# One step of a hybrid convolution and sparse-attention transformer layer

A Trainium2 kernel in raw Bass, and a series of changes to it. Each change is traced through the code, then its result is given.

The kernel runs a feed-forward block, a mixing block (convolution branch plus attention over selected keys), an output projection and a second feed-forward block on 64 sample and 512 prompt tokens. Weights stream through two slots: the sync engine loads `w_raw`, the scalar engine writes `w_hi`, `split_lo` writes `w_lo`, and the tensor engine multiplies hi and lo parts into PSUM pairs called ping (half 0) and pong (half 1). The vector engine finds the top-k threshold by a 31-step bit search, reduces gathered keys into `G`, and masks grouped value sums into `mz`. Every ordering between engines is a hand-counted semaphore, and some of them get a start value from `dve.sem_inc` so that the first waits pass.

## The inputs

The reference program's inputs, by name, type and shape:

~~~text
x_prompt: float32 [1, 512, 1024]
x_sample: float32 [8, 8, 1024]
cache_k: float32 [1, 320, 128, 8, 64]
cache_v: float32 [1, 320, 128, 8, 64]
cache_idx_k: float32 [1, 320, 128, 32]
state_conv: float32 [1, 8, 30, 512]
page_table: int32 [8, 32]
g_ffn1: float32 [1, 1024]
w_ffn1_in: float32 [1, 1024, 5632]
w_ffn1_out: float32 [1, 2816, 1024]
g_mix: float32 [1, 1024]
w_in: float32 [1, 1024, 4904]
g_q: float32 [1, 64]
g_k: float32 [1, 64]
w_dw: float32 [1, 31, 512]
b_dw: float32 [1, 512]
g_cln: float32 [1, 512]
b_cln: float32 [1, 512]
w_cout: float32 [1, 512, 1024]
w_aout: float32 [1, 512, 1024]
w_o: float32 [1, 1024, 1024]
g_ffn2: float32 [1, 1024]
w_ffn2_in: float32 [1, 1024, 5632]
w_ffn2_out: float32 [1, 2816, 1024]
~~~

## The kernel

This version passes the check below. Parts that the changes do not touch are left out, as marked.

~~~python
from contextlib import ExitStack
import numpy as np
import concourse.bass as bass
from concourse import mybir
ALU = mybir.AluOpType
ACT = mybir.ActivationFunctionType
AX = mybir.AxisListType
F32 = mybir.dt.float32
F32R = mybir.dt.float32r
BF16 = mybir.dt.bfloat16
I32 = mybir.dt.int32
P = 128
D = 1024
SEQ, NSEQ, NEW = 512, 8, 8
NS = NSEQ * NEW
NT = NS + SEQ
HALF = NT // 2
KD = D // P
FF = 2816
KF = FF // P
H, HD = 8, 64
DA = H * HD
KA = DA // P
IH, ID = 8, 32
CW = 31
DC = 512
KC = DC // P
PAGE, NPAGE, NPHYS = 128, 32, 320
PAST = PAGE * NPAGE
TOPK_S, TOPK_P = 256, 128
WIDTH = PAST // 2 + NS
TB = 5
EPS = 1e-6
IDX_SCALE = (IH * ID) ** -0.5
BARRED = -1e38
TAKEN = -3e38
OFF = -1e30
P_IN = 2 * DC + 3 * DA + IH * ID + ID + IH + 2 * D
COL_A, COL_B = 0, DC
COL_Q, COL_K, COL_V = 2 * DC, 2 * DC + DA, 2 * DC + 2 * DA
COL_I = 2 * DC + 3 * DA
NI = IH * ID + ID + IH
COL_GC = COL_I + NI
COL_GA = COL_GC + D
def block_cols(tb):
    return (0, P) if tb == 0 else (NS + P * (tb - 1), NS + P * tb)
def constants():
    c = {}
    p = np.arange(P)
    c["ident"] = np.eye(P, dtype=np.float32)
    pos = np.zeros((P, TB), np.float32)
    pos[:, 0] = np.where(p < NS, PAST + p % NEW, p - NS)
    for tb in range(1, TB):
        pos[:, tb] = P * (tb - 1) + p
    for name, d in (("rope", HD), ("ropei", ID)):
        half = d // 2
        inv = np.float32(10000.0) ** (-np.arange(half, dtype=np.float32) * np.float32(2.0 / d))
        ang = (pos[:, :, None] * inv.astype(np.float32)[None, None, :]).astype(np.float32)
        c[name] = np.concatenate([np.cos(ang), np.sin(ang)], axis=-1).astype(np.float32)
    r_k4, r_q = p // 64, p % 64 // 8
    m = np.zeros((P, NSEQ, P), np.float32)
    for s in range(NSEQ):
        m[:, s, :] = (r_k4[:, None] == p[None, :] // 64) & (p[None, :] % 64 // 8 == s) & (r_q[:, None] == p[None, :] % 8)
    c["spread"] = m
    c["pair"] = (p[:, None] % 64 == p[None, :] % 64).astype(np.float32)
    c["first"] = ((p[:, None] < 64) & (p[None, :] == p[:, None] + 64)).astype(np.float32)
    t = np.arange(NS)
    c["newmask"] = np.where((t[:, None] // NEW == t[None, :] // NEW) & (t[None, :] <= t[:, None]), 0.0, BARRED).astype(np.float32)
    c["causal"] = np.where(p[None, :] <= p[:, None], 0.0, BARRED).astype(np.float32)
    c["digit"] = np.broadcast_to(np.arange(16, dtype=np.float32)[None, :, None], (P, 16, 8)).copy()
    c["slotno"] = np.broadcast_to(np.arange(TOPK_S, dtype=np.float32), (NS, TOPK_S)).copy()
    c["headmask"] = (p[:, None] % 8 == np.arange(DA)[None, :] // HD).astype(np.float32)
    c["qsel"] = (p[:, None] // 8 == np.arange(16)[None, :]).astype(np.float32)
    c["ownq"] = np.broadcast_to((p[:, None] % 8 == np.arange(8)[None, :])[:, None, :], (P, 32, 8)).astype(np.float32).copy()
    c["pcol"] = p[:, None].astype(np.float32)
    return c
def hybrid_step(nc, inp, con, out):
    ctx = ExitStack()
    with ctx:
        base0 = 16512
        used = {}
        def place(off, items):
            res = []
            for name, shape, dt in items:
                size = int(np.prod(shape[1:])) * (2 if dt == BF16 else 4)
                size = (size + 31) // 32 * 32
                assert off + size <= 229344, (name, off, size)
                res.append(nc.alloc_sbuf_tensor_at(name, list(shape), dt, offset=off))
                used[name] = (off, size)
                off += size
            return res, off
        (xT, h_hi, h_lo, w_raw, w_hi, w_lo, rstd, ident, ones, g1c, gmc, g2c, causal, ptile), arena = place(base0, [
            ("xT", (P, KD, NT), F32), ("h_hi", (P, KD, NT), F32R), ("h_lo", (P, KD, NT), F32R),
            ("w_raw", (P, 2, 1024), F32), ("w_hi", (P, 2, 1024), F32R), ("w_lo", (P, 2, 1024), F32R),
            ("rstd", (P, NT), F32), ("ident", (P, P), F32), ("ones", (P, P), F32),
            ("g1c", (P, KD), F32), ("gmc", (P, KD), F32), ("g2c", (P, KD), F32), ("causal", (P, P), F32),
            ("ptile", (P, 2), I32)])
        (small, ismall, wconv, bconv, gcln, bcln, gqb, gkb, slotbias, nb, slotidx, wv), arena = place(arena, [
# ... lines 99 to 101 left out
        (a_hi, a_lo, silu_g, prod_t), _ = place(arena, [
            ("a_hi", (P, KF, NT), F32R), ("a_lo", (P, KF, NT), F32R), ("silu_g", (P, 2, NT), F32), ("prod_t", (P, 2, NT), F32)])
        (sq, hf, xnat), _ = place(arena, [("sq", (P, KD, NT), F32), ("hf", (P, 2, NT), F32), ("xnat", (P, TB, D), F32)])
        (vn, qT, kT, iT, wisc, S, attT, idxT), m1 = place(arena, [
            ("vn", (P, TB, DA), F32), ("qT", (P, KA, NT), F32), ("kT", (P, KA, NT), F32), ("iT", (P, 3, NT), F32),
# ... lines 107 to 142 left out
        (m_hi, m_lo, sg1, sg2), _ = place(m2, [
            ("m_hi", (P, KD, NT), F32R), ("m_lo", (P, KD, NT), F32R), ("sg1", (P, 2, NT), F32), ("sg2", (P, 2, NT), F32)])
        (mc,), _ = place(used["kT"][0], [("mc", (P, 2, NT), F32)])
        assert e_ <= used["attT"][0] + used["attT"][1]
        (ropet, ropei), _ = place(lookups, [("ropet", (P, TB, HD), F32), ("ropei", (P, TB, ID), F32)])
        ps = ctx.enter_context(nc.psum_tensor("ps", [P, 8, 512], F32))
        q_dram = nc.dram_tensor("q_scratch", (NS, DA), F32, kind="Internal").ap()
        wi_dram = nc.dram_tensor("wi_scratch", (NS, IH), F32, kind="Internal").ap()
        idx_dram = nc.dram_tensor("idx_scratch", (16, 8, NSEQ, 16), F32, kind="Internal").ap()
        sems = {}
        def S_(name):
            if name not in sems:
                sems[name] = ctx.enter_context(nc.semaphore(name))
            return sems[name]
        block = ctx.enter_context(nc.Block())
        U_FFN = KD // 4 * 2 * (FF // 256) + 4 * 6
        U1, UA = 0, U_FFN
        UB = UA + 16
        UM = UB + 8
        UO = UM + 24
        U2 = UO + 8
        C_FFN = 11 + 2
        def pair_ps(half, m):
            return ps[:, 4 * half + 2 * m:4 * half + 2 * m + 2, 0:HALF]
        def halves(ap):
            return ap.rearrange("p (h n) -> p h n", h=2)
        win_v = inp["w_in"].rearrange("o (k p) n -> p (o k) n", p=P)
        @block.sync
        def _(sp):
            def load(u, src, slot, n):
                sp.wait_ge(S_("lo_ready"), u + 1)
                sp.sem_inc(S_("load_turn"), 1)
                dst = w_raw[:, slot, 0:n]
                sp.dma_start(dst.rearrange("p (k n) -> p k n", k=src.shape[1]), src).then_inc(S_(f"raw{slot}"), 16)
            def ffn(u0, w1, w2):
                v1 = w1.rearrange("o (k p) n -> p (o k) n", p=P)
                v2 = w2.rearrange("o (k p) n -> p (o k) n", p=P)
                with sp.Fori(0, FF // 256) as i:
                    for j in range(4):
                        load(u0 + 4 * i + j, v1[:, 4 * (j % 2):4 * (j % 2) + 4, bass.ds(i * 256 + (j // 2) * FF, 256)], j % 2, 1024)
                with sp.Fori(0, 2) as i:
                    for j in range(12):
                        k0 = 4 * (j % 6)
                        k1 = min(k0 + 4, KF)
                        load(u0 + 44 + 12 * i + j, v2[:, k0:k1, bass.ds(i * 512 + (j // 6) * 256, 256)], j % 2, (k1 - k0) * 256)
# ... lines 188 to 224 left out
        def _(pe):
            turns = [0]
            def turn(mm):
                turns[0] += 1
                mm.then_inc(S_("row_tile_done"), 1)
                pe.wait_ge(S_("row_tile_done"), turns[0])
            def unit(u, slot, x_hi, x_lo, kc0, nk, half, first, last):
                pe.wait_ge(S_("lo_ready"), u + 3)
                hi = w_hi[:, slot, 0:nk * 256].rearrange("p (k n) -> p k n", k=nk)
                lo = w_lo[:, slot, 0:nk * 256].rearrange("p (k n) -> p k n", k=nk)
                for m in range(2):
                    for k in range(nk):
                        for w, x, fst in ((hi, x_hi, True), (hi, x_lo, False), (lo, x_hi, False)):
                            for hf_ in range(2):
                                mm = pe.matmul(ps[:, 4 * half + 2 * m + hf_, 0:HALF], w[:, k, m * P:(m + 1) * P],
                                               x[:, kc0 + k, hf_ * HALF:(hf_ + 1) * HALF],
                                               start=(first and k == 0 and fst), stop=(last and k == nk - 1 and w is lo))
                mm.then_inc(S_("unit_used"), 1)
            def norm_sums(n):
                for k in range(KD):
                    pe.wait_ge(S_("sq_ready"), KD * n + k + 1)
                    for hf_ in range(2):
                        mm = pe.matmul(ps[:, hf_, 0:HALF], ones[:, :], sq[:, k, hf_ * HALF:(hf_ + 1) * HALF],
                                       start=(k == 0), stop=(k == KD - 1))
                mm.then_inc(S_("sums_ready"), 1)
            def ffn(f, u0, ping0, pong0, hbase):
                pe.wait_ge(S_("h_ready"), hbase + KD)
                with pe.Fori(0, FF // 256) as i:
                    pe.wait_ge(S_("ping_free"), i + (ping0 + 1))
# ... lines 254 to 281 left out
            norm_sums(1)
            pe.wait_ge(S_("h_ready"), 2 * KD)
            u = UA
            for g, n in enumerate((NI, DA, DA, DA)):
                for j in range(4):
# ... lines 287 to 289 left out
                    for tb in range(TB):
# ... lines 291 to 294 left out
                        for k in range(2):
                            kk = 2 * j + k
                            pe.matmul(ps[:, s % 8, 0:n], h_hi[:, kk, c0:c1], hi[:, k, :], start=(kk == 0), stop=False)
                            pe.matmul(ps[:, s % 8, 0:n], h_lo[:, kk, c0:c1], hi[:, k, :], start=False, stop=False)
                            mm = pe.matmul(ps[:, s % 8, 0:n], h_hi[:, kk, c0:c1], lo[:, k, :], start=False, stop=(kk == KD - 1))
                        if j == 3 and tb < TB - 1:
                            mm.then_inc(S_("nat_done"), 1)
# ... lines 302 to 330 left out
            def scores_w(i):
                s, hp = i // 4, i % 4
                pe.wait_ge(S_("relu_ready"), i + 1)
                mm = pe.matmul(ps[:, hp, :], wst[:, s, :], relud[:, i % 2, :], start=(s == 0), stop=(s == NSEQ - 1))
                mm.then_inc(S_("scores_done"), 1)
# ... lines 336 to 370 left out
            for pr in range(2):
                if pr == 1:
                    pe.wait_ge(S_("u_ready"), 2)
                for half in range(2):
                    for j in range(2):
                        unit(u, u % 2, h_hi, h_lo, 4 * j, 4, half, j == 0, j == 1)
                        u += 1
            pe.wait_ge(S_("u_ready"), 4)
# ... lines 379 to 418 left out
            pe.wait_ge(S_("idx_back"), 16 * NSEQ)
            for c in range(2):
                mm = pe.transpose(ps[:, 6, c * NS:(c + 1) * NS], idxr[:, c * P:(c + 1) * P], ident[0:NS, 0:NS])
            mm.then_inc(S_("idxT_done"), 1)
            for r in (0, 64):
                for h in range(r // 64, H, 2):
                    mm = pe.matmul(ps[0:NS, 4, h * NS:(h + 1) * NS], qT[r:r + 64, h // 2, 0:NS], kT[r:r + 64, h // 2, 0:NS], start=(h == 0), stop=True,
                                   skip_group_check=True)
                turn(mm)
            pe.wait_ge(S_("logits_ready"), NS)
            for h in range(H):
                for c in range(2):
                    mm = pe.transpose(ps[0:NS, h // 2, (h % 2) * 256 + c * P:(h % 2) * 256 + (c + 1) * P], G[:, c * H + h, :], ident[:, :])
            mm.then_inc(S_("logitsT_done"), 1)
            pe.wait_ge(S_("probs_ready"), 1)
            for c in range(2):
                for h in range(H):
                    pe.transpose(ps[:, 5 + c, h * NS:(h + 1) * NS], L[:, h, c * P:(c + 1) * P], ident[0:NS, 0:NS])
            for h in range(H):
# ... lines 438 to 441 left out
                r = 64 * (h % 2)
                mm = pe.matmul(ps[r:r + 64, 5, (h // 2) * NS:(h // 2 + 1) * NS], vn[0:NS, 0, h * HD:(h + 1) * HD], pnT[:, h, :],
                               start=(h < 2), stop=True, skip_group_check=True)
            with pe.Fori(0, 4) as g:
                for qi in range(16):
                    j = qi % 4
                    pe.wait_ge(S_(f"kv_in{j}"), 32 * (16 + 4 * g + qi // 4 + 1))
                    pe.wait_ge(S_("zq_ready"), 16 * g + (qi + 1))
                    if qi == 0:
                        pe.wait_ge(S_("mz_ready"), g)
                    for c in range(2):
                        mm = pe.matmul(ps[:, 0, :], zq[:, j, c, 120 - 8 * qi:248 - 8 * qi], kv[:, j, c, :],
                                       start=(qi == 0 and c == 0), stop=(qi == 15 and c == 1))
                    mm.then_inc(S_("pv_used"), 1)
                pe.wait_ge(S_("mz_ready"), g + 1)
                for hp in range(KA):
                    mm = pe.matmul(ps[:, 4, bass.ds(16 * g + hp * NS, 16)], mz[:, hp * P:(hp + 1) * P], qsel[:, :],
                                   start=True, stop=True, skip_group_check=True)
                mm.then_inc(S_("att_group"), 1)
            pe.wait_ge(S_("atts_evac"), 1)
            n = 0
            for b in range(1, 4):
                nk = P * (b + 1)
                for h in range(IH):
# ... lines 466 to 473 left out
            def plogits(i):
                b, h = steps[i]
                r = 64 * (h % 2)
                if i >= 2:
                    pe.wait_ge(S_("plog_used"), i - 1)
                pe.matmul(ps[:, i % 2, 0:P * (b + 1)], qT[r:r + 64, h // 2, NS + P * b:NS + P * (b + 1)], kT[r:r + 64, h // 2, NS:NS + P * (b + 1)],
                          start=True, stop=True).then_inc(S_("plog_done"), 1)
            def pturn(i):
                b, h = steps[i]
                pe.wait_ge(S_("pprob_ready"), i + 1)
                if i >= 2:
                    pe.wait_ge(S_("pturn_evac"), i - 1)
                for kb in range(b + 1):
                    mm = pe.transpose(ps[:, 2 + i % 2, kb * P:(kb + 1) * P], Pp[:, i % 2, kb * P:(kb + 1) * P], ident[:, :])
                mm.then_inc(S_("pturn_done"), 1)
            def pvalue(i):
                b, h = steps[i]
                r = 64 * (h % 2)
                pe.wait_ge(S_("pturn_evac"), i + 1)
                if i >= 4:
                    pe.wait_ge(S_("patt_evac"), i // 2 - 1)
                for kb in range(b + 1):
                    mm = pe.matmul(ps[r:r + 64, 4 + i // 2 % 2, 0:P], vn[:, kb + 1, h * HD:(h + 1) * HD], pTp[:, i % 2, kb, :],
                                   start=(kb == 0), stop=(kb == b))
                mm.then_inc(S_("patt_done"), 1)
# ... lines 499 to 509 left out
                unit(6 * i + UM, 0, h_hi, h_lo, 0, 4, 0, True, False)
                unit(6 * i + (UM + 1), 1, h_hi, h_lo, 4, 4, 0, False, True)
                pe.wait_ge(S_("mpong_free"), 2 * i + 1)
                unit(6 * i + (UM + 2), 0, c_hi, c_lo, 0, 4, 1, True, True)
                pe.wait_ge(S_("mping_free"), 2 * i + 2)
                unit(6 * i + (UM + 3), 1, h_hi, h_lo, 0, 4, 0, True, False)
                unit(6 * i + (UM + 4), 0, h_hi, h_lo, 4, 4, 0, False, True)
                pe.wait_ge(S_("mpong_free"), 2 * i + 2)
                unit(6 * i + (UM + 5), 1, t_hi, t_lo, 0, 4, 1, True, True)
            pe.wait_ge(S_("m_ready"), KD)
            with pe.Fori(0, 2) as i:
                for half in range(2):
                    pe.wait_ge(S_("o_free"), 2 * i + (half + 1))
                    unit(4 * i + (UO + 2 * half), 0, m_hi, m_lo, 0, 4, half, True, False)
                    unit(4 * i + (UO + 2 * half + 1), 1, m_hi, m_lo, 4, 4, half, False, True)
            norm_sums(2)
            ffn(1, U2, C_FFN, C_FFN, 2 * KD)
            pe.wait_ge(S_("pong_free"), 2 * C_FFN + 1)
            for tb in range(TB):
# ... lines 529 to 538 left out
        def _(act):
            own = [0]
            def link(ins):
                own[0] += 1
                ins.then_inc(S_("act_own"), 1)
            def settle():
                act.wait_ge(S_("act_own"), own[0])
            def split_hi(u, slot, n=1024, k=None):
                act.wait_ge(S_(f"raw{slot}"), 16 * (k + 1))
                act.wait_ge(S_("unit_used"), u + 1)
                act.activation(w_hi[:, slot, 0:n], w_raw[:, slot, 0:n], ACT.Copy).then_inc(S_("hi_ready"), 1)
            def squares(n):
                for k in range(KD):
                    act.activation(sq[:, k, :], xT[:, k, :], ACT.Square).then_inc(S_("sq_ready"), 1)
            def root(n):
                act.wait_ge(S_("ms_ready"), n + 1)
                act.activation(rstd[:, :], rstd[:, :], ACT.Sqrt).then_inc(S_("root_ready"), 1)
            def ffn(u0, ping0, f):
                with act.Fori(0, FF // 256) as i:
                    h0 = u0 // 2
                    split_hi(4 * i + (u0 + 1), 1, k=2 * i + h0)
                    split_hi(4 * i + (u0 + 2), 0, k=2 * i + (h0 + 1))
                    act.wait_ge(S_("unit_used"), 4 * i + (u0 + 4))
                    act.wait_ge(S_("prod_taken"), 2 * i + (22 * f))
                    for m in range(2):
                        ins = act.activation(halves(silu_g[:, m, :]), pair_ps(0, m), ACT.Silu)
                        ins.then_inc(S_("silu_ready" if m == 0 else "ping_free"), 1)
                    split_hi(4 * i + (u0 + 3), 1, k=2 * i + (h0 + 1))
                    split_hi(4 * i + (u0 + 4), 0, k=2 * i + (h0 + 2))
                for i in range(2):
                    h0 = u0 // 2 + 22
                    for j in range(1, 13):
                        if f == 0 or i == 0 or j < 12:
# ... lines 572 to 699 left out
            def pexp(i):
                b = i // H
                nk = P * (b + 1)
                act.wait_ge(S_("plog_used"), i + 1)
                if i >= 2:
                    act.wait_ge(S_("pturn_done"), i - 1)
                act.activation(Pp[:, i % 2, 0:nk], Lp[:, i % 2, 0:nk], ACT.Exp, scale=-1.0, bias=small[:, 56 + i % 2:57 + i % 2],
                               accum_out=small[:, 58 + i % 2:59 + i % 2]).then_inc(S_("pexp_ready"), 1)
            def pevac(i):
                b = i // H
                act.wait_ge(S_("pturn_done"), i + 1)
                if i >= 2:
                    act.wait_ge(S_("patt_done"), i - 1)
                act.activation(pTp[:, i % 2, 0:b + 1, :], ps[:, 2 + i % 2, 0:P * (b + 1)].rearrange("p (a n) -> p a n", n=P), ACT.Copy)\
                    .then_inc(S_("pturn_evac"), 1)
            def pout(i):
                b, hp = i // 8, (i % 8) // 2
                act.wait_ge(S_("patt_done"), i + 1)
                act.activation(attT[:, hp, NS + P * b:NS + P * (b + 1)], ps[:, 4 + i // 2 % 2, 0:P], ACT.Copy).then_inc(S_("patt_evac"), 1)
# ... lines 719 to 722 left out
                    pevac(i - 1)
                if i >= 2 and (i - 2) % 2 == 1:
                    pout(i - 2)
            h0 = UM // 2
            split_hi(UM, 0, k=h0)
            with act.Fori(0, 4) as i:
                split_hi(6 * i + (UM + 1), 1, k=3 * i + h0)
                split_hi(6 * i + (UM + 2), 0, k=3 * i + (h0 + 1))
                act.wait_ge(S_("unit_used"), 6 * i + (UM + 4))
                act.wait_ge(S_("m_ready"), 2 * i)
                for m in range(2):
                    act.activation(halves(sg1[:, m, :]), pair_ps(0, m), ACT.Sigmoid).then_inc(S_("sg1_ready" if m == 0 else "mping_free"), 1)
                split_hi(6 * i + (UM + 3), 1, k=3 * i + (h0 + 1))
                split_hi(6 * i + (UM + 4), 0, k=3 * i + (h0 + 2))
                split_hi(6 * i + (UM + 5), 1, k=3 * i + (h0 + 2))
                act.wait_ge(S_("unit_used"), 6 * i + (UM + 7))
                for m in range(2):
                    act.activation(halves(sg2[:, m, :]), pair_ps(0, m), ACT.Sigmoid).then_inc(S_("sg2_ready" if m == 0 else "mping_free"), 1)
                split_hi(6 * i + (UM + 6), 0, k=3 * i + (h0 + 3))
# ... lines 742 to 748 left out
        def _(dve):
            own = [0]
            def link(ins):
                own[0] += 1
                ins.then_inc(S_("dve_own"), 1)
                return ins
            def settle():
                dve.wait_ge(S_("dve_own"), own[0])
            def lk(ins):
                link(ins)
                settle()
            def split_lo(u, slot, n=1024):
                dve.wait_ge(S_("hi_ready"), u + 1)
                dve.tensor_tensor(w_lo[:, slot, 0:n], w_raw[:, slot, 0:n], w_hi[:, slot, 0:n].bitcast(F32), ALU.subtract)\
                    .then_inc(S_("lo_ready"), 1)
            def norm(n, gain):
                dve.wait_ge(S_("sums_ready"), n + 1)
                dve.tensor_scalar(halves(rstd[:, :]), ps[:, 0:2, 0:HALF], 1.0 / D, EPS, ALU.mult, ALU.add).then_inc(S_("ms_ready"), 1)
                dve.wait_ge(S_("root_ready"), n + 1)
                lk(dve.reciprocal(rstd[:, :], rstd[:, :]))
                for k in range(KD):
                    t = hf[:, k % 2, :]
                    lk(dve.scalar_tensor_tensor(out=t, in0=xT[:, k, :], scalar=gain[:, k:k + 1], in1=rstd[:, :], op0=ALU.mult, op1=ALU.mult))
                    lk(dve.tensor_copy(h_hi[:, k, :], t))
                    dve.tensor_tensor(h_lo[:, k, :], t, h_hi[:, k, :].bitcast(F32), ALU.subtract).then_inc(S_("h_ready"), 1)
                dve.wait_ge(S_("h_ready"), KD * (n + 1))
            def ffn(u0, f):
                with dve.Fori(0, FF // 256) as i:
                    for j in range(1, 5):
                        split_lo(4 * i + (u0 + j), j % 2)
                    dve.wait_ge(S_("unit_used"), 4 * i + (u0 + 6))
                    dve.wait_ge(S_("ping_free"), i + (C_FFN * f + 2))
                    for m in range(2):
                        dve.tensor_tensor(halves(prod_t[:, m, :]), halves(silu_g[:, m, :]), pair_ps(1, m), ALU.mult).then_inc(S_("prod_taken"), 1)
                    dve.wait_ge(S_("prod_taken"), 2 * i + (22 * f + 2))
                    dve.sem_inc(S_("pong_free"), 1)
                    for m in range(2):
                        dve.tensor_copy(a_hi[:, bass.ds(2 * i + m, 1), :].rearrange("p o n -> p (o n)"), prod_t[:, m, :]).then_inc(S_("ahi_ready"), 1)
                    dve.wait_ge(S_("ahi_ready"), 2 * i + (22 * f + 2))
                    for m in range(2):
                        dve.tensor_tensor(a_lo[:, bass.ds(2 * i + m, 1), :].rearrange("p o n -> p (o n)"), prod_t[:, m, :],
                                          a_hi[:, bass.ds(2 * i + m, 1), :].rearrange("p o n -> p (o n)").bitcast(F32), ALU.subtract)\
                            .then_inc(S_("act_ready"), 1)
                    dve.wait_ge(S_("act_ready"), 2 * i + (22 * f + 2))
                for i in range(2):
                    for half in range(2):
                        for j in range(6 * half + 1, 6 * half + 7):
                            if f == 0 or i == 0 or j < 12:
                                split_lo(12 * i + (u0 + 44 + j), j % 2, n=512 if j % 6 == 5 else 1024)
                        dve.wait_ge(S_("unit_used"), 12 * i + (u0 + 44 + 6 * half + 5 + 3))
                        for m in range(2):
                            xm = halves(xT[:, 4 * i + 2 * half + m, :])
                            ins = dve.scalar_tensor_tensor(out=xm, in0=pair_ps(half, m), scalar=0.5, in1=xm, op0=ALU.mult, op1=ALU.add)
                            ins.then_inc(S_("x_updated" if m == 0 else ("ping_free" if half == 0 else "pong_free")), 1)
            dve.sem_inc(S_("lo_ready"), 2)
            dve.sem_inc(S_("unit_used"), 2)
            dve.sem_inc(S_("ping_free"), 1)
            dve.sem_inc(S_("pong_free"), 1)
            dve.sem_inc(S_("kv_used"), 4)
            dve.sem_inc(S_("pv_used"), 4)
            dve.sem_inc(S_("mping_free"), 1)
            dve.sem_inc(S_("mpong_free"), 1)
            dve.sem_inc(S_("o_free"), 2)
            dve.memset(ones[:, :], 1.0).then_inc(S_("ones_ready"), 1)
            split_lo(0, 0)
            dve.wait_ge(S_("gain_in"), 16 * 14)
            dve.wait_ge(S_("xt_evac"), 2 * TB)
            norm(0, g1c)
            ffn(U1, 0)
            norm(1, gmc)
            dve.wait_ge(S_("rope_in"), 32)
            dve.wait_ge(S_("nat_evac"), TB)
            x = idxn[:, :, 0:288].rearrange("p b (h two d) -> p b h two d", two=2, d=16)
# ... lines 822 to 824 left out
            def rope(x1, x2, o1, o2, cos, sin, a, b):
                link(dve.tensor_tensor(a, x1, cos, ALU.mult))
                lk(dve.tensor_tensor(b, x2, sin, ALU.mult))
                lk(dve.tensor_tensor(a, a, b, ALU.subtract))
                link(dve.tensor_tensor(b, x1, sin, ALU.mult))
                lk(dve.tensor_tensor(x2, x2, cos, ALU.mult))
                link(dve.tensor_tensor(o2, b, x2, ALU.add))
                lk(dve.tensor_copy(o1, a))
            def bc(tab, c0, c1, nh):
                return tab[:, :, c0:c1].unsqueeze(2).to_broadcast([P, TB, nh, c1 - c0])
# ... lines 835 to 842 left out
            for w, (src, g) in enumerate(((qn, gqb), (kn, gkb))):
# ... lines 844 to 856 left out
                rope(v4[:, :, :, 0, :], v4[:, :, :, 1, :], v4[:, :, :, 0, :], v4[:, :, :, 1, :],
                     bc(ropet, 0, 32, H), bc(ropet, 32, 64, H), rt1[:, :, :, :], rt2[:, :, :, :])
                dve.sem_inc(S_("qk_ready"), 1)
            dve.wait_ge(S_("nat_stored"), 1)
            dve.wait_ge(S_("qkT_evac"), 2 * TB)
# ... lines 862 to 871 left out
            settle()
            dve.sem_inc(S_("qbd_ready"), 1)
            dve.wait_ge(S_("scores_done"), 4 * NSEQ)
            for half in range(2):
                dst = S[64 * half:64 * half + 64, 0:PAST // 2].rearrange("p (g k f) -> p k g f", g=16, f=4)
                for pr in range(2):
                    for k2 in range(2):
                        link(dve.tensor_copy(dst[:, :, :, 2 * pr + k2],
                                             ps[64 * k2:64 * k2 + 64, 2 * half + pr, :].rearrange("p (k g) -> p k g", g=16)))
            link(dve.memset(S[0:64, PAST // 2:WIDTH], BARRED))
            dve.wait_ge(S_("newdots_done"), 1)
# ... lines 883 to 888 left out
            lk(dve.tensor_copy(S[64:128, PAST // 2:WIDTH], relud[0:NS, 1, 64:64 + NS]))
            dve.sem_inc(S_("S_ready"), 1)
            def u_part(pr, m):
                ch = 2 * pr + m
                a = pair_ps(0, m)
                sg = halves(sgb[:, m, :])
                link(dve.tensor_tensor(U_s[:, ch, :, CW - 1:CW - 1 + NEW], sgb[:, m, 0:NS].rearrange("p (s t) -> p s t", s=NSEQ),
                                       a[:, 0, 0:NS].rearrange("p (s t) -> p s t", s=NSEQ), ALU.mult))
                link(dve.tensor_tensor(U_p[:, ch, CW - 1:CW - 1 + HALF - NS], sg[:, 0, NS:HALF], a[:, 0, NS:HALF], ALU.mult))
                dve.tensor_tensor(U_p[:, ch, CW - 1 + HALF - NS:CW - 1 + SEQ], sg[:, 1, :], a[:, 1, :], ALU.mult).then_inc(S_("u_ready"), 1)
# ... lines 899 to 943 left out
            def count(thr, op, dst):
                return dve.tensor_scalar(EQ[:, :], S[:, :], thr, 0.0, op, ALU.add, accum_out=dst)
            link(dve.memset(flip, -1))
            link(dve.memset(cur, 0))
            link(dve.memset(bit, 1 << 30))
            link(dve.memset(msb, -(1 << 31)))
            count(0.0, ALU.is_ge, small[:, 0:1]).then_inc(S_("cnt_ready"), 1)
            settle()
            dve.wait_ge(S_("tot_ready"), 1)
            lk(dve.tensor_scalar(okay, ps[:, 7, 0:1], float(TOPK_S), None, ALU.is_ge))
            link(dve.copy_predicated(flip, okay, msb))
            lk(dve.copy_predicated(cur, okay, msb))
            with dve.Fori(0, 31) as i:
                dve.wait_ge(S_("search"), 4 * i)
                dve.scalar_tensor_tensor(out=x_, in0=cur, scalar=bit, in1=flip, op0=ALU.bitwise_or, op1=ALU.bitwise_xor).then_inc(S_("search"), 1)
                dve.wait_ge(S_("search"), 4 * i + 1)
                count(x_.bitcast(F32), ALU.is_ge, small[:, 0:1]).then_inc(S_("cnt_ready"), 1)
                dve.wait_ge(S_("tot_ready"), i + 2)
                dve.tensor_scalar(okay, ps[:, 7, 0:1], float(TOPK_S), -1.0, ALU.is_ge, ALU.mult).then_inc(S_("search"), 1)
                dve.wait_ge(S_("search"), 4 * i + 2)
                dve.scalar_tensor_tensor(out=cur, in0=okay, scalar=bit, in1=cur, op0=ALU.bitwise_and, op1=ALU.bitwise_or).then_inc(S_("search"), 1)
                dve.wait_ge(S_("search"), 4 * i + 3)
                dve.tensor_scalar(bit, bit, 1, None, ALU.logical_shift_right).then_inc(S_("search"), 1)
            dve.wait_ge(S_("search"), 4 * 31)
            lk(dve.tensor_tensor(x_, cur, flip, ALU.bitwise_xor))
            thr = x_.bitcast(F32)
            lk(dve.tensor_scalar(SEL[:, :], S[:, :], thr, 0.0, ALU.is_gt, ALU.add, accum_out=small[:, 1:2]))
            count(thr, ALU.is_equal, small[:, 2:3]).then_inc(S_("cnt_ready"), 1)
            dve.wait_ge(S_("cnt_ready"), 33)
            link(dve.tensor_tensor_scan(CUM[:, :], EQ[:, :], EQ[:, :], 0.0, ALU.add, ALU.max))
            dve.wait_ge(S_("tot_ready"), 33)
            lk(dve.tensor_scalar(small[:, 3:4], ps[:, 7, 0:1], -1.0, float(TOPK_S), ALU.mult, ALU.add))
            lk(dve.scalar_tensor_tensor(out=EQ[:, :], in0=CUM[:, :], scalar=small[:, 3:4], in1=EQ[:, :], op0=ALU.is_le, op1=ALU.mult))
# ... lines 977 to 1004 left out
            def own_slots(s):
                dve.wait_ge(S_("slots_done"), s + 1)
                lk(dve.tensor_tensor(diag[:, :, :], ps[:, 5 + s % 2, 0:256].rearrange("p (x q) -> p x q", q=8), ownq[:, :, :], ALU.mult))
                lk(dve.tensor_reduce(rowidx[:, s, :], diag[:, :, :], AX.X, ALU.add))
            for s in range(NSEQ):
                if s:
                    dve.wait_ge(S_("slots_done"), s)
                for half in range(2):
                    pg = slice(16 * half, 16 * half + 16)
                    c0 = 64 * half + 8 * s
                    dg = digit[:, :, :].unsqueeze(1).to_broadcast([P, 16, 16, 8])
                    link(dve.tensor_tensor(ohA[:, pg, :, :], adig[:, :, c0:c0 + 8].unsqueeze(2).to_broadcast([P, 16, 16, 8]), dg, ALU.is_equal))
                    lk(dve.tensor_tensor(ohB[:, pg, :, :], bdig[:, :, c0:c0 + 8].unsqueeze(2).to_broadcast([P, 16, 16, 8]), dg, ALU.is_equal))
                    for v in range(2):
                        ins = dve.tensor_tensor(ohV[:, pg, v, :, :], ohB[:, pg, :, :], tab[:, v, s, pg, :].unsqueeze(2).to_broadcast([P, 16, 16, 8]), ALU.mult)
                        if half and v:
                            ins.then_inc(S_("onehot_ready"), 1)
                        else:
# ... lines 1023 to 1025 left out
            own_slots(NSEQ - 1)
            dve.scalar_tensor_tensor(out=rowidx[:, :, 0:16], in0=rowidx[:, :, 16:32], scalar=256.0, in1=rowidx[:, :, 0:16],
                                     op0=ALU.mult, op1=ALU.add).then_inc(S_("rows_ready"), 1)
            dve.wait_ge(S_("idxT_done"), 1)
            dve.tensor_copy(idxT[:, :, :], ps[:, 6, 0:2 * NS].rearrange("p (c q) -> p c q", c=2)).then_inc(S_("idxT_ready"), 1)
            with dve.Fori(0, NS // 4) as i:
                for j in range(4):
                    dve.wait_ge(S_(f"kv_in{j}"), 32 * i + 32)
                    dve.wait_ge(S_(f"qb{j}"), 16 * i + 16)
                    dve.wait_ge(S_("logits_ready"), 4 * i + j)
                    dve.tensor_tensor(kprod[:, :, :], kv[:, j, :, :], qb[:, j, :].unsqueeze(1).to_broadcast([P, 2, DA]), ALU.mult)\
                        .then_inc(S_("kv_used"), 1)
                    dve.wait_ge(S_("kv_used"), 4 * i + (j + 5))
                    dve.tensor_reduce(G[:, :, bass.ds(4 * i + j, 1)].rearrange("p c o -> p (c o)"),
                                      kprod[:, :, :].rearrange("p c (h d) -> p (c h) d", h=H), AX.X, ALU.add).then_inc(S_("logits_ready"), 1)
            dve.wait_ge(S_("logitsT_done"), 1)
            link(dve.tensor_tensor(L[:, :, 0:TOPK_S], ps[0:NS, 0:4, :].rearrange("p b (h n) -> p (b h) n", h=2),
                                   slotbias[:, :].unsqueeze(1).to_broadcast([NS, H, TOPK_S]), ALU.add))
            lk(dve.tensor_tensor(L[:, :, TOPK_S:TOPK_S + NS], ps[0:NS, 4, :].rearrange("p (h n) -> p h n", h=H),
                                 nb[:, :].unsqueeze(1).to_broadcast([NS, H, NS]), ALU.add))
            mx, sm = small[0:NS, 8:16], small[0:NS, 16:24]
            lk(dve.tensor_reduce(mx, L[:, :, :], AX.X, ALU.max))
            dve.tensor_tensor(L[:, :, :], L[:, :, :], mx.unsqueeze(2).to_broadcast([NS, H, TOPK_S + NS]), ALU.subtract).then_inc(S_("shift_ready"), 1)
            dve.wait_ge(S_("exp_ready"), 1)
            lk(dve.tensor_reduce(sm, L[:, :, :], AX.X, ALU.add))
            lk(dve.reciprocal(sm, sm))
            dve.tensor_tensor(L[:, :, :], L[:, :, :], sm.unsqueeze(2).to_broadcast([NS, H, TOPK_S + NS]), ALU.mult).then_inc(S_("probs_ready"), 1)
            dve.wait_ge(S_("hm_in"), 32)
            with dve.Fori(0, 4) as g:
                dve.wait_ge(S_("pv_used"), 16 * g + 20)
                dve.wait_ge(S_("att_group"), g)
                dve.tensor_tensor(mz[:, :], ps[:, 0, :], headmask[:, :], ALU.mult).then_inc(S_("mz_ready"), 1)
            dve.wait_ge(S_("att_group"), 4)
            lk(dve.tensor_copy(attT[:, :, 0:NS], ps[:, 4, 0:KA * NS].rearrange("p (k q) -> p k q", k=KA)))
            dve.tensor_tensor(attT[:, :, 0:NS], attT[:, :, 0:NS], ps[:, 5, 0:KA * NS].rearrange("p (k q) -> p k q", k=KA), ALU.add)\
                .then_inc(S_("atts_evac"), 1)
            link(dve.tensor_copy(biasp[:, 0, 0:P], causal[:, :]))
            n = 0
            for b in range(1, 4):
                nk = P * (b + 1)
                for h in range(IH):
                    dve.wait_ge(S_("prelu_ready"), n + 1)
# ... lines 1068 to 1083 left out
            def pmask(i):
                b = i // H
                nk = P * (b + 1)
                dve.wait_ge(S_("plog_done"), i + 1)
                if i >= 2:
                    dve.wait_ge(S_("pexp_ready"), i - 1)
                dve.tensor_tensor_reduce(Lp[:, i % 2, 0:nk], ps[:, i % 2, 0:nk], biasp[:, b, 0:nk], -HD ** -0.5, -TAKEN,
                                         ALU.add, ALU.min, small[:, 56 + i % 2:57 + i % 2]).then_inc(S_("plog_used"), 1)
            def pquot(i):
                b = i // H
                nk = P * (b + 1)
                dve.wait_ge(S_("pexp_ready"), i + 1)
                lk(dve.reciprocal(small[:, 60 + i % 2:61 + i % 2], small[:, 58 + i % 2:59 + i % 2]))
                dve.tensor_scalar(Pp[:, i % 2, 0:nk], Pp[:, i % 2, 0:nk], small[:, 60 + i % 2:61 + i % 2], None, ALU.mult)\
                    .then_inc(S_("pprob_ready"), 1)
# ... lines 1099 to 1108 left out
            with dve.Fori(0, 4) as i:
# ... lines 1110 to 1125 left out
                    dve.tensor_tensor(mc[:, m, :], mc[:, m, :], sg2[:, m, :], ALU.add).then_inc(S_("merge_step"), 1)
                dve.wait_ge(S_("merge_step"), 4 * i + 2)
                mh = [m_hi[:, bass.ds(2 * i + m, 1), :].rearrange("p o n -> p (o n)") for m in range(2)]
                ml = [m_lo[:, bass.ds(2 * i + m, 1), :].rearrange("p o n -> p (o n)") for m in range(2)]
                for m in range(2):
                    dve.tensor_copy(mh[m], mc[:, m, :]).then_inc(S_("merge_step"), 1)
                dve.wait_ge(S_("merge_step"), 4 * i + 4)
                for m in range(2):
                    dve.tensor_tensor(ml[m], mc[:, m, :], mh[m].bitcast(F32), ALU.subtract).then_inc(S_("m_ready"), 1)
                dve.wait_ge(S_("m_ready"), 2 * i + 2)
            for pr in range(4):
                for j in (1, 2):
                    split_lo(UO + 2 * pr + j, j % 2)
                dve.wait_ge(S_("unit_used"), UO + 2 * pr + 4)
                for m in range(2):
                    xm = halves(xT[:, 2 * pr + m, :])
                    ins = dve.tensor_tensor(xm, xm, pair_ps(pr % 2, m), ALU.add)
                    ins.then_inc(S_("x_updated" if m == 0 else "o_free"), 1)
            norm(2, g2c)
# ... lines 1145 to 1150 left out
        def _(pool):
            def split_lo(u, slot, n):
                pool.wait_ge(S_("hi_ready"), u + 1)
                pool.tensor_tensor(w_lo[:, slot, 0:n], w_raw[:, slot, 0:n], w_hi[:, slot, 0:n].bitcast(F32), ALU.subtract)\
                    .then_inc(S_("lo_ready"), 1)
# ... lines 1156 to 1189 left out
            pool.wait_ge(S_("qrep_ready"), 1)
            pool.sem_inc(S_("nat_stored"), 1)
            pool.dma_start(spread[:, :, :], con["spread"]).then_inc(S_("spread_in"), 16)
            pool.dma_start(ptb[:, :], inp["page_table"].rearrange("(o s) n -> o (s n)", o=1).to_broadcast([P, NSEQ * NPAGE])).then_inc(S_("tab_in"), 16)
# ... lines 1194 to 1216 left out
            for w, name in enumerate(("cache_k", "cache_v")):
# ... lines 1218 to 1221 left out
                with pool.Fori(0, NS // 4) as i:
                    for j in range(4):
                        pool.wait_ge(S_("pv_used" if w else "kv_used"), 4 * i + (j + 1))
                        pool.tensor_copy(slotidx[:, j, :], idxT[:, :, bass.ds(4 * i + j, 1)].rearrange("p c o -> p (c o)")).then_inc(S_("slot_set"), 1)
                        pool.wait_ge(S_("slot_set"), 4 * i + (NS * w + j + 1))
                        pool.sem_inc(S_("gather_turn"), 1)
                        for c in range(2):
                            pool.indirect_dma_start(kv[:, j, c, :], None, rows, bass.IndirectOffsetOnAxis(ap=slotidx[:, j, c:c + 1], axis=0))\
# ... lines 1230 to 1232 left out
_IN = ["x_prompt", "x_sample", "cache_k", "cache_v", "cache_idx_k", "state_conv", "page_table", "g_ffn1", "w_ffn1_in",
       "w_ffn1_out", "g_mix", "w_in", "g_q", "g_k", "w_dw", "b_dw", "g_cln", "b_cln", "w_cout", "w_aout", "w_o",
       "g_ffn2", "w_ffn2_in", "w_ffn2_out"]
_OUT = [("y_prompt", (SEQ, D), (1, SEQ, D)), ("y_sample", (NS, D), (NSEQ, NEW, D)),
# ... lines 1237 to 1240 left out
def kernel(**inputs):
# ... lines 1242 to 1245 left out
    for name in _IN:
        a = np.ascontiguousarray(inputs[name])
        if name in ("x_prompt", "x_sample"):
            a = a.reshape(-1, D)
        arrays[name] = a
        inp[name] = nc.dram_tensor(name, a.shape, mybir.dt.from_np(a.dtype), kind="ExternalInput").ap()
    for name, a in constants().items():
        arrays["c_" + name] = a
        con[name] = nc.dram_tensor("c_" + name, a.shape, F32, kind="ExternalInput").ap()
    for name, shape, _ in _OUT:
        out[name] = nc.dram_tensor("o_" + name, shape, F32, kind="ExternalOutput").ap()
# ... lines 1257 to 1260 left out
~~~

## The check

Each version is built for the chip and then run in the instruction-level simulator with its race detector on. The run must end, and the outputs must be finite and agree with the reference within bounds. A version can fail by a data race (a PSUM bank conflict among them), a semaphore race, a deadlock, NaN or inf, wrong values, a read of memory that it has not written, or a refusal by the build. The simulator fills memory that was never written with NaN and refuses most reads of bytes that still belong to an earlier tile.

## Change 1, to the kernel above

This one passes the check and is taken as given; a later change starts from it.

~~~diff
--- before.py
+++ after.py
@@ -54,7 +54,7 @@
         pos[:, tb] = P * (tb - 1) + p
     for name, d in (("rope", HD), ("ropei", ID)):
         half = d // 2
-        inv = np.float32(10000.0) ** (-np.arange(half, dtype=np.float32) * np.float32(2.0 / d))
+        inv = 10000.0 ** (-np.arange(half) * (2.0 / d))
         ang = (pos[:, :, None] * inv.astype(np.float32)[None, None, :]).astype(np.float32)
         c[name] = np.concatenate([np.cos(ang), np.sin(ang)], axis=-1).astype(np.float32)
     r_k4, r_q = p // 64, p % 64 // 8
~~~

## Change 2, on top of change 1

~~~diff
--- before.py
+++ after.py
@@ -425,7 +425,7 @@
                     mm = pe.matmul(ps[0:NS, 4, h * NS:(h + 1) * NS], qT[r:r + 64, h // 2, 0:NS], kT[r:r + 64, h // 2, 0:NS], start=(h == 0), stop=True,
                                    skip_group_check=True)
                 turn(mm)
-            pe.wait_ge(S_("logits_ready"), NS)
+            pe.wait_ge(S_("logits_ready"), NS + 1)
             for h in range(H):
                 for c in range(2):
                     mm = pe.transpose(ps[0:NS, h // 2, (h % 2) * 256 + c * P:(h % 2) * 256 + (c + 1) * P], G[:, c * H + h, :], ident[:, :])
@@ -448,12 +448,12 @@
                     pe.wait_ge(S_(f"kv_in{j}"), 32 * (16 + 4 * g + qi // 4 + 1))
                     pe.wait_ge(S_("zq_ready"), 16 * g + (qi + 1))
                     if qi == 0:
-                        pe.wait_ge(S_("mz_ready"), g)
+                        pe.wait_ge(S_("mz_ready"), g + 1)
                     for c in range(2):
                         mm = pe.matmul(ps[:, 0, :], zq[:, j, c, 120 - 8 * qi:248 - 8 * qi], kv[:, j, c, :],
                                        start=(qi == 0 and c == 0), stop=(qi == 15 and c == 1))
                     mm.then_inc(S_("pv_used"), 1)
-                pe.wait_ge(S_("mz_ready"), g + 1)
+                pe.wait_ge(S_("mz_ready"), g + 2)
                 for hp in range(KA):
                     mm = pe.matmul(ps[:, 4, bass.ds(16 * g + hp * NS, 16)], mz[:, hp * P:(hp + 1) * P], qsel[:, :],
                                    start=True, stop=True, skip_group_check=True)
@@ -729,7 +729,7 @@
                 split_hi(6 * i + (UM + 1), 1, k=3 * i + h0)
                 split_hi(6 * i + (UM + 2), 0, k=3 * i + (h0 + 1))
                 act.wait_ge(S_("unit_used"), 6 * i + (UM + 4))
-                act.wait_ge(S_("m_ready"), 2 * i)
+                act.wait_ge(S_("m_ready"), 2 * i + 1)
                 for m in range(2):
                     act.activation(halves(sg1[:, m, :]), pair_ps(0, m), ACT.Sigmoid).then_inc(S_("sg1_ready" if m == 0 else "mping_free"), 1)
                 split_hi(6 * i + (UM + 3), 1, k=3 * i + (h0 + 1))
@@ -780,7 +780,7 @@
                     dve.wait_ge(S_("ping_free"), i + (C_FFN * f + 2))
                     for m in range(2):
                         dve.tensor_tensor(halves(prod_t[:, m, :]), halves(silu_g[:, m, :]), pair_ps(1, m), ALU.mult).then_inc(S_("prod_taken"), 1)
-                    dve.wait_ge(S_("prod_taken"), 2 * i + (22 * f + 2))
+                    dve.wait_ge(S_("prod_taken"), 2 * i + (22 * f + 3))
                     dve.sem_inc(S_("pong_free"), 1)
                     for m in range(2):
                         dve.tensor_copy(a_hi[:, bass.ds(2 * i + m, 1), :].rearrange("p o n -> p (o n)"), prod_t[:, m, :]).then_inc(S_("ahi_ready"), 1)
@@ -809,6 +809,8 @@
             dve.sem_inc(S_("mping_free"), 1)
             dve.sem_inc(S_("mpong_free"), 1)
             dve.sem_inc(S_("o_free"), 2)
+            for name in ("search", "prod_taken", "logits_ready", "mz_ready", "att_group", "m_ready"):
+                dve.sem_inc(S_(name), 1)
             dve.memset(ones[:, :], 1.0).then_inc(S_("ones_ready"), 1)
             split_lo(0, 0)
             dve.wait_ge(S_("gain_in"), 16 * 14)
@@ -954,17 +956,17 @@
             link(dve.copy_predicated(flip, okay, msb))
             lk(dve.copy_predicated(cur, okay, msb))
             with dve.Fori(0, 31) as i:
-                dve.wait_ge(S_("search"), 4 * i)
+                dve.wait_ge(S_("search"), 4 * i + 1)
                 dve.scalar_tensor_tensor(out=x_, in0=cur, scalar=bit, in1=flip, op0=ALU.bitwise_or, op1=ALU.bitwise_xor).then_inc(S_("search"), 1)
-                dve.wait_ge(S_("search"), 4 * i + 1)
+                dve.wait_ge(S_("search"), 4 * i + 2)
                 count(x_.bitcast(F32), ALU.is_ge, small[:, 0:1]).then_inc(S_("cnt_ready"), 1)
                 dve.wait_ge(S_("tot_ready"), i + 2)
                 dve.tensor_scalar(okay, ps[:, 7, 0:1], float(TOPK_S), -1.0, ALU.is_ge, ALU.mult).then_inc(S_("search"), 1)
-                dve.wait_ge(S_("search"), 4 * i + 2)
+                dve.wait_ge(S_("search"), 4 * i + 3)
                 dve.scalar_tensor_tensor(out=cur, in0=okay, scalar=bit, in1=cur, op0=ALU.bitwise_and, op1=ALU.bitwise_or).then_inc(S_("search"), 1)
-                dve.wait_ge(S_("search"), 4 * i + 3)
+                dve.wait_ge(S_("search"), 4 * i + 4)
                 dve.tensor_scalar(bit, bit, 1, None, ALU.logical_shift_right).then_inc(S_("search"), 1)
-            dve.wait_ge(S_("search"), 4 * 31)
+            dve.wait_ge(S_("search"), 4 * 31 + 1)
             lk(dve.tensor_tensor(x_, cur, flip, ALU.bitwise_xor))
             thr = x_.bitcast(F32)
             lk(dve.tensor_scalar(SEL[:, :], S[:, :], thr, 0.0, ALU.is_gt, ALU.add, accum_out=small[:, 1:2]))
@@ -1032,7 +1034,7 @@
                 for j in range(4):
                     dve.wait_ge(S_(f"kv_in{j}"), 32 * i + 32)
                     dve.wait_ge(S_(f"qb{j}"), 16 * i + 16)
-                    dve.wait_ge(S_("logits_ready"), 4 * i + j)
+                    dve.wait_ge(S_("logits_ready"), 4 * i + (j + 1))
                     dve.tensor_tensor(kprod[:, :, :], kv[:, j, :, :], qb[:, j, :].unsqueeze(1).to_broadcast([P, 2, DA]), ALU.mult)\
                         .then_inc(S_("kv_used"), 1)
                     dve.wait_ge(S_("kv_used"), 4 * i + (j + 5))
@@ -1053,9 +1055,9 @@
             dve.wait_ge(S_("hm_in"), 32)
             with dve.Fori(0, 4) as g:
                 dve.wait_ge(S_("pv_used"), 16 * g + 20)
-                dve.wait_ge(S_("att_group"), g)
+                dve.wait_ge(S_("att_group"), g + 1)
                 dve.tensor_tensor(mz[:, :], ps[:, 0, :], headmask[:, :], ALU.mult).then_inc(S_("mz_ready"), 1)
-            dve.wait_ge(S_("att_group"), 4)
+            dve.wait_ge(S_("att_group"), 5)
             lk(dve.tensor_copy(attT[:, :, 0:NS], ps[:, 4, 0:KA * NS].rearrange("p (k q) -> p k q", k=KA)))
             dve.tensor_tensor(attT[:, :, 0:NS], attT[:, :, 0:NS], ps[:, 5, 0:KA * NS].rearrange("p (k q) -> p k q", k=KA), ALU.add)\
                 .then_inc(S_("atts_evac"), 1)
@@ -1132,7 +1134,7 @@
                 dve.wait_ge(S_("merge_step"), 4 * i + 4)
                 for m in range(2):
                     dve.tensor_tensor(ml[m], mc[:, m, :], mh[m].bitcast(F32), ALU.subtract).then_inc(S_("m_ready"), 1)
-                dve.wait_ge(S_("m_ready"), 2 * i + 2)
+                dve.wait_ge(S_("m_ready"), 2 * i + 3)
             for pr in range(4):
                 for j in (1, 2):
                     split_lo(UO + 2 * pr + j, j % 2)
~~~

Six semaphores get an initial increment from the vector engine, and most of the waits on them rise by one. Two things are to be checked: whether `silu_g` is overwritten only after both `prod_t` products have read it, given the scalar engine's wait for `2 * i + (22 * f)` on `prod_taken`, and whether every `m_lo` chunk is written before the tensor engine, which waits for `KD` on `m_ready`, reads it.

`prod_taken` now starts at 1, while the scalar engine still waits for `2 * i + (22 * f)`, one product short of all earlier ones. The wait above it needs `unit_used` at `4 * i + (u0 + 4)`. That counter starts at 2, a unit adds one, and matmuls complete in program order (the Trainium skill, "TensorE: Matmul & The Clock Gate"), so unit `4 * i + u0 + 1` is done. That unit needed its `split_lo`, which the vector engine issues in pass `i`, behind the previous pass's wait for 1 + 22f + 2i on `prod_taken`, that is, both products. They have read `silu_g` before the Silu writes it.

`m_ready` ends at 1 + 8 = 9, so `KD` = 8 can leave chunk 7 open. Unit `UO` reads chunks 0 to 3. Unit `UO + 1` reads 4 to 7 and needs `split_lo(UO + 1)`, issued behind the vector engine's wait for 2·3 + 3 = 9.

Each other changed wait rises by the one that its counter gained, and names the same event.

Verdict: it passes the check.

Result: the version passed the check.

## Change 3, on top of change 2

~~~diff
--- before.py
+++ after.py
@@ -516,7 +516,7 @@
                 unit(6 * i + (UM + 4), 0, h_hi, h_lo, 4, 4, 0, False, True)
                 pe.wait_ge(S_("mpong_free"), 2 * i + 2)
                 unit(6 * i + (UM + 5), 1, t_hi, t_lo, 0, 4, 1, True, True)
-            pe.wait_ge(S_("m_ready"), KD)
+            pe.wait_ge(S_("m_ready"), KD + 1)
             with pe.Fori(0, 2) as i:
                 for half in range(2):
                     pe.wait_ge(S_("o_free"), 2 * i + (half + 1))
@@ -559,7 +559,7 @@
                     split_hi(4 * i + (u0 + 1), 1, k=2 * i + h0)
                     split_hi(4 * i + (u0 + 2), 0, k=2 * i + (h0 + 1))
                     act.wait_ge(S_("unit_used"), 4 * i + (u0 + 4))
-                    act.wait_ge(S_("prod_taken"), 2 * i + (22 * f))
+                    act.wait_ge(S_("prod_taken"), 2 * i + (22 * f + 1))
                     for m in range(2):
                         ins = act.activation(halves(silu_g[:, m, :]), pair_ps(0, m), ACT.Silu)
                         ins.then_inc(S_("silu_ready" if m == 0 else "ping_free"), 1)
~~~

The tensor engine's `m_ready` wait before the output projection and the scalar engine's `prod_taken` wait before `silu_g` is written each rise by one. Two things are to be checked: whether `m_ready` reaches `KD + 1` exactly when all `KD` chunks of `m_lo` are written, and whether `prod_taken` reaches `2 * i + (22 * f + 1)` in both calls of `ffn` without a cycle of waits.

`m_ready` starts at 1. Each of the four merge passes adds two, one on completion of each subtraction into `ml[m]`, so it ends at 1 + 8 = 9, which is `KD + 1`. With seven chunks written it stands at 8, so the tensor engine passes only with all eight. The units from `UM` onward that feed the merge stand before this wait in the tensor queue, so none is blocked by it.

`prod_taken` also starts at 1 and gains 22 in each call of 11 passes. Pass `i` of call `f` now needs 22f + 2i products, those of all earlier passes. The first call begins with 1, which is there; the second needs 23 = 1 + 22; the last pass needs 43 of 45. The products of pass `i - 1` wait for `ping_free` and for that pass's four units. The Silu that raises `ping_free`, and the `split_hi` calls for those units, precede the new wait in the scalar queue. No circle closes.

Verdict: it passes the check.

Result: the version passed the check.

## Change 4, to the kernel above

~~~diff
--- before.py
+++ after.py
@@ -425,7 +425,7 @@
                     mm = pe.matmul(ps[0:NS, 4, h * NS:(h + 1) * NS], qT[r:r + 64, h // 2, 0:NS], kT[r:r + 64, h // 2, 0:NS], start=(h == 0), stop=True,
                                    skip_group_check=True)
                 turn(mm)
-            pe.wait_ge(S_("logits_ready"), NS)
+            pe.wait_ge(S_("logits_ready"), NS + 1)
             for h in range(H):
                 for c in range(2):
                     mm = pe.transpose(ps[0:NS, h // 2, (h % 2) * 256 + c * P:(h % 2) * 256 + (c + 1) * P], G[:, c * H + h, :], ident[:, :])
@@ -448,7 +448,7 @@
                     pe.wait_ge(S_(f"kv_in{j}"), 32 * (16 + 4 * g + qi // 4 + 1))
                     pe.wait_ge(S_("zq_ready"), 16 * g + (qi + 1))
                     if qi == 0:
-                        pe.wait_ge(S_("mz_ready"), g)
+                        pe.wait_ge(S_("mz_ready"), g + 1)
                     for c in range(2):
                         mm = pe.matmul(ps[:, 0, :], zq[:, j, c, 120 - 8 * qi:248 - 8 * qi], kv[:, j, c, :],
                                        start=(qi == 0 and c == 0), stop=(qi == 15 and c == 1))
~~~

Two tensor engine waits, on `logits_ready` before the transposes of `G` and on `mz_ready` at the start of each value group, rise by one. Two things are to be checked: whether `logits_ready` receives enough increments to reach `NS + 1`, and whether `mz_ready` can reach `g + 1` before the matmuls of group `g` that increment `pv_used`.

`logits_ready` is raised by the `dve.tensor_reduce` into `G`: `dve.Fori(0, NS // 4)` makes 16 trips with 4 values of `j`, one increment each, 64 in all. The tensor engine asks for `NS + 1` = 65 before it transposes `G`. After the last reduction the vector engine stops at `dve.wait_ge(S_("logitsT_done"), 1)`, and `logitsT_done` is raised by the last of those transposes. So the tensor engine holds at 64 of 65, for an increment that nothing makes, and the vector engine, at 0 of 1, waits for the tensor engine.

`mz_ready` carries a second fault. Group 0 would need it at 1 before its first matmul. The vector engine adds that 1 with its product into `mz`, which waits for `pv_used` at 20. That counter starts at 4 and takes the other 16 from group 0's own matmuls, behind the raised wait. This circle lies later in the tensor engine's program than the transposes of `G`, so the `logits_ready` wait is met first and nothing behind it is issued.

Verdict: it deadlocks.

Result: the version deadlocked.

~~~text
DeadlockException: Deadlock detected!
simulate(): machine quiescent with 50 timeline(s) still parked — deadlock:
  core 0 I-3165: parked on DeviceAcquire { device: Engine { engine: PE, component: WAIT_STAGE }, role: OTHER, parts: DeviceParts { mask: 65535, mode: 0 } }
  core 0 I-3165: parked on SemWait { wait: SyncWait { sync_type: semaphore, id: 165, ant_name: Some("logits_ready"), wait_mode: sem_ge_imm, wait_value: Some(65), wait_reg: None }, receive_overhead_ns: 29 }
  core 0 I-3166: parked on DeviceAcquire { device: Engine { engine: PE, component: WAIT_STAGE }, role: OTHER, parts: DeviceParts { mask: 65535, mode: 0 } }
  core 0 I-3167: parked on DeviceAcquire { device: Engine { engine: PE, component: WAIT_STAGE }, role: OTHER, parts: DeviceParts { mask: 65535, mode: 0 } }
[cut]
~~~

## Change 5, on top of change 2

~~~diff
--- before.py
+++ after.py
@@ -453,7 +453,7 @@
                         mm = pe.matmul(ps[:, 0, :], zq[:, j, c, 120 - 8 * qi:248 - 8 * qi], kv[:, j, c, :],
                                        start=(qi == 0 and c == 0), stop=(qi == 15 and c == 1))
                     mm.then_inc(S_("pv_used"), 1)
-                pe.wait_ge(S_("mz_ready"), g + 2)
+                pe.wait_ge(S_("mz_ready"), g + 1)
                 for hp in range(KA):
                     mm = pe.matmul(ps[:, 4, bass.ds(16 * g + hp * NS, 16)], mz[:, hp * P:(hp + 1) * P], qsel[:, :],
                                    start=True, stop=True, skip_group_check=True)
@@ -516,7 +516,7 @@
                 unit(6 * i + (UM + 4), 0, h_hi, h_lo, 4, 4, 0, False, True)
                 pe.wait_ge(S_("mpong_free"), 2 * i + 2)
                 unit(6 * i + (UM + 5), 1, t_hi, t_lo, 0, 4, 1, True, True)
-            pe.wait_ge(S_("m_ready"), KD)
+            pe.wait_ge(S_("m_ready"), KD + 1)
             with pe.Fori(0, 2) as i:
                 for half in range(2):
                     pe.wait_ge(S_("o_free"), 2 * i + (half + 1))
@@ -559,7 +559,7 @@
                     split_hi(4 * i + (u0 + 1), 1, k=2 * i + h0)
                     split_hi(4 * i + (u0 + 2), 0, k=2 * i + (h0 + 1))
                     act.wait_ge(S_("unit_used"), 4 * i + (u0 + 4))
-                    act.wait_ge(S_("prod_taken"), 2 * i + (22 * f))
+                    act.wait_ge(S_("prod_taken"), 2 * i + (22 * f + 1))
                     for m in range(2):
                         ins = act.activation(halves(silu_g[:, m, :]), pair_ps(0, m), ACT.Silu)
                         ins.then_inc(S_("silu_ready" if m == 0 else "ping_free"), 1)
~~~

The tensor engine's second `mz_ready` wait in each value group falls by one, while its `m_ready` wait and the scalar engine's `prod_taken` wait rise by one. Two things are to be checked: whether `mz_ready` at `g + 1` implies that `mz` holds group `g` before the `qsel` matmuls read it, and whether `m_ready` at `KD + 1` and `prod_taken` at `2 * i + (22 * f + 1)` are reachable.

`mz_ready` starts at 1 in the version this change starts from, and each `dve.tensor_tensor(mz[:, :], ps[:, 0, :], headmask[:, :], ALU.mult)` adds one. It therefore stands at `g + 1` once group `g - 1` is in `mz`, and at `g + 2` once group `g` is. The tensor engine already passed `g + 1` at `qi == 0`, so the lowered wait holds back nothing; in group 0 the start value meets both.

The vector engine begins group 0's product at `pv_used` 4 + 16 = 20, on completion of the last value matmul. The `qsel` matmuls follow that matmul directly, and their stationary operand is `mz`, whose load may be pulled ahead of matmuls in flight (the Trainium skill, "TensorE: Matmul & The Clock Gate"). They read `mz` before its first write.

`m_ready` ends at 1 + 8 = `KD + 1`, and `prod_taken` needs at most 43 of 1 + 44, so both raised waits are reachable. The read of `mz` in group 0 takes bytes not yet written as `mz`, on a chip as well.

Verdict: it reads memory that it has not written, or goes out of bounds.

Result: the version read memory that it had not written, or went out of bounds.

~~~text
RuntimeError: Attempt to read data for sbuf tensor mz_140 (id: 97) accessed memory that's potentially conflicting with
  - ohV_124 (line 88, 
~~~

## Change 6, on top of change 2

~~~diff
--- before.py
+++ after.py
@@ -729,7 +729,7 @@
                 split_hi(6 * i + (UM + 1), 1, k=3 * i + h0)
                 split_hi(6 * i + (UM + 2), 0, k=3 * i + (h0 + 1))
                 act.wait_ge(S_("unit_used"), 6 * i + (UM + 4))
-                act.wait_ge(S_("m_ready"), 2 * i + 1)
+                act.wait_ge(S_("m_ready"), 2 * i)
                 for m in range(2):
                     act.activation(halves(sg1[:, m, :]), pair_ps(0, m), ACT.Sigmoid).then_inc(S_("sg1_ready" if m == 0 else "mping_free"), 1)
                 split_hi(6 * i + (UM + 3), 1, k=3 * i + (h0 + 1))
~~~

The scalar engine's `m_ready` wait before it writes `sg1` in the merge loop falls from `2 * i + 1` to `2 * i`. Two things are to be checked: whether every read of `sg1` from the previous iteration has finished before the Sigmoid overwrites it, and whether the first-half PSUM pairs hold iteration `i`'s complete sums when that Sigmoid reads them.

`m_ready` starts at 1 here, so `2 * i` asks for 2i - 1 subtractions into `ml[m]`, where the version it starts from asked for 2i. Each merge pass ends with the vector engine's wait for `2 * i + 3`, so passes up to `i - 2` are complete, and one subtraction of pass `i - 1` is too. The only instruction that this wait no longer covers is the other subtraction, which reads `mc` and `mh[m]` and writes `ml[m]`. Both subtractions stand behind `dve.wait_ge(S_("merge_step"), 4 * i + 4)`, after the `mc` sums are finished, and from there to the loop's end nothing names `sg1`. Pass 0 has no earlier read.

The Sigmoid also waits for `unit_used` at `6 * i + (UM + 4)`. From a start of 2 that means units `6 * i + UM` and `6 * i + (UM + 1)` are done: chunks 0 to 3 and 4 to 7, a complete sum in half 0. The next unit on that half waits for `mping_free` at `2 * i + 2`. It starts at 1, gains two per pass, and reaches that value with the second `sg1` Sigmoid, so the pairs stay intact until read.

Verdict: it passes the check.

Result: the version passed the check.

## Change 7, on top of change 2

~~~diff
--- before.py
+++ after.py
@@ -54,7 +54,7 @@
         pos[:, tb] = P * (tb - 1) + p
     for name, d in (("rope", HD), ("ropei", ID)):
         half = d // 2
-        inv = 10000.0 ** (-np.arange(half) * (2.0 / d))
+        inv = np.float32(10000.0) ** (-np.arange(half, dtype=np.float32) * np.float32(2.0 / d))
         ang = (pos[:, :, None] * inv.astype(np.float32)[None, None, :]).astype(np.float32)
         c[name] = np.concatenate([np.cos(ang), np.sin(ang)], axis=-1).astype(np.float32)
     r_k4, r_q = p // 64, p % 64 // 8
@@ -516,7 +516,7 @@
                 unit(6 * i + (UM + 4), 0, h_hi, h_lo, 4, 4, 0, False, True)
                 pe.wait_ge(S_("mpong_free"), 2 * i + 2)
                 unit(6 * i + (UM + 5), 1, t_hi, t_lo, 0, 4, 1, True, True)
-            pe.wait_ge(S_("m_ready"), KD)
+            pe.wait_ge(S_("m_ready"), KD + 1)
             with pe.Fori(0, 2) as i:
                 for half in range(2):
                     pe.wait_ge(S_("o_free"), 2 * i + (half + 1))
@@ -559,7 +559,7 @@
                     split_hi(4 * i + (u0 + 1), 1, k=2 * i + h0)
                     split_hi(4 * i + (u0 + 2), 0, k=2 * i + (h0 + 1))
                     act.wait_ge(S_("unit_used"), 4 * i + (u0 + 4))
-                    act.wait_ge(S_("prod_taken"), 2 * i + (22 * f))
+                    act.wait_ge(S_("prod_taken"), 2 * i + (22 * f + 1))
                     for m in range(2):
                         ins = act.activation(halves(silu_g[:, m, :]), pair_ps(0, m), ACT.Silu)
                         ins.then_inc(S_("silu_ready" if m == 0 else "ping_free"), 1)
~~~

The rotary inverse frequencies go back to float32 arithmetic, and the tensor engine's `m_ready` wait and the scalar engine's `prod_taken` wait each rise by one. Two things are to be checked: whether the `rope` and `ropei` tables agree with the reference closely enough for the same keys to be selected, and whether `m_ready` reaches `KD + 1` and `prod_taken` reaches `2 * i + (22 * f + 1)` without a deadlock.

The restored line is, character for character, the one in the kernel printed at the top, which passes the check; the `ang`, `np.cos` and `np.sin` lines are untouched. `np.float32(2.0 / d)` is 1/32 for `rope` and 1/16 for `ropei`, both exact, so only the power itself is rounded. The counters' start value of 1 and the shifted waits enter no operand. The tables, the scores in `S` and the bit search over them therefore give the printed kernel's keys.

`m_ready` starts at 1 and gains two in each of four merge passes, ending at 9 = `KD + 1` with the eighth chunk; the units that feed those passes precede the wait in the tensor queue. `prod_taken` starts at 1 and gains 22 per call. Pass `i` of call `f` needs 22f + 2i products: the second call opens at 23 = 1 + 22, and the largest wait is 43 of 45. Those products depend on Silus and `split_hi` calls that the scalar engine issued ahead of this wait, so no engine waits on itself.

Verdict: it passes the check.

Result: the version passed the check.
